# A change to a kernel

A Trainium2 kernel in raw Bass. Each change is traced through the code before it is run; then its result is given, and at the end why.

## The inputs

From the reference program:

~~~python
D_MODEL = 1024
BATCH = 1
SEQ = 1024
DEPTH = 2
N_MIXERS = 2
HEAD_DIM_A = 64
DIL_GROUPS = ((128, 1), (512, 4), (2048, 16))
HEADS_PER_GROUP_A = 6
N_HEADS_A = HEADS_PER_GROUP_A * len(DIL_GROUPS)
WIDTH_A = N_HEADS_A * HEAD_DIM_A
N_BUCKETS = 32
T5_MAX_DISTANCE = 1024
N_HEADS_B = 16
QK_NOPE_DIM = 64
QK_ROPE_DIM = 32
V_HEAD_DIM = 64
Q_LORA_RANK = 256
KV_LORA_RANK = 128
WIDTH_B = N_HEADS_B * V_HEAD_DIM
IN_B = Q_LORA_RANK + KV_LORA_RANK + QK_ROPE_DIM + WIDTH_B
ROPE_THETA = 10000.0
Q_BLOCK = 128
DEPTH_A = (DEPTH + N_MIXERS - 1) // N_MIXERS
DEPTH_B = DEPTH // N_MIXERS
DEEPNORM_ALPHA = (2.0 * DEPTH) ** 0.25
DEEPNORM_BETA = (8.0 * DEPTH) ** -0.25
LN_EPS = 1e-5
RMS_EPS = 1e-6
NEG_INF = -1e30
DA_HEADS = 4
DA_QK_DIM = 64
DA_V_DIM = 2 * DA_QK_DIM
DA_ROT_DIM = DA_QK_DIM // 4
ROPE_THETA_2 = 500000.0
RET_HEADS = 4
RET_QK_DIM = 32
RET_V_DIM = 2 * RET_QK_DIM
RET_THETA = 10000.0
RET_CHUNK = 128
POOL_GROUPS = 4
POOL_DIM = 64
IN_WIDTH = 2560
D_FF = 2816
def setup_inputs(seed=0):
    out = dict(first_inputs(seed))
    for name, value in second_inputs(seed + 1).items():
        if name != "x":
            out[name + "_2"] = value
    return out
def setup_inputs(seed=0):
    import zlib
    import numpy as np
    out = dict(_drawn_inputs(seed))
    spreads = {}
    factors = {'rel_bias': 8.0, 'ada_b': 8.0, 'b_q_norm': 8.0, 'b_w_uq': 7.866, 'b_kv_norm': 8.0}
    for name, (base, spread) in spreads.items():
        noise = np.random.default_rng([zlib.crc32(name.encode()), seed]).standard_normal(out[name].shape)
        drawn = base * np.exp(spread * noise) if base else spread * noise
        out[name] = __import__('jax').numpy.asarray(drawn.astype(out[name].dtype))
    for name, factor in factors.items():
        out[name] = (out[name] * factor).astype(out[name].dtype)
    return out
~~~

## The kernel

This version passes the check below. Parts that the changes do not touch are left out, as marked.

~~~python
import math
from contextlib import ExitStack
import numpy as np
import concourse.bass as bass
from concourse import mybir
F32 = mybir.dt.float32
F32R = mybir.dt.float32r
BF16 = mybir.dt.bfloat16
ALU = mybir.AluOpType
ACT = mybir.ActivationFunctionType
AXX = mybir.AxisListType.X
ALPHA = 4.0 ** 0.25
NS = 11
# ... lines 14 to 71 left out
class Signals:
# ... lines 73 to 75 left out
    def up(self, name, key=None, by=1):
        assert self.of.setdefault(name, self.program) == self.program, (name, self.of[name], self.program)
        self.n[name] = self.n.get(name, 0) + by
        self.value[name, key] = self.n[name]
        return self.sems.get(name), by
    def also(self, name, key):
        self.value[name, key] = self.n[name]
    def at(self, name, key=None):
        return (name, self.value[name, key]) if self.emitting else (name, self.value.get((name, key), 0))
    def last(self, name):
        return name, self.n.get(name, 0)
class Nothing:
    def then_inc(self, sem, by):
        return self
# ... lines 90 to 92 left out
    def wait_ge(self, name, value):
        if self.passed.get(name, 0) < value:
            self.passed[name] = value
            if self.e is not None:
                self.e.wait_ge(self.sig.sems[name], value)
    def matmul(self, *a, **k):
        return self.none if self.e is None else self.e.matmul(*a, **k)
    def transpose(self, *a):
        return self.none if self.e is None else self.e.transpose(*a)
    def activation(self, *a, **k):
        return self.none if self.e is None else self.e.activation(*a, **k)
    def tensor_copy(self, *a):
        return self.none if self.e is None else self.e.tensor_copy(*a)
    def tensor_tensor(self, *a):
        return self.none if self.e is None else self.e.tensor_tensor(*a)
# ... lines 108 to 137 left out
        self.next, self.holds, self.before = {}, {}, {}
# ... lines 139 to 143 left out
        self.before[key] = [self.holds[x] for x in b if x in self.holds]
# ... lines 145 to 152 left out
    def free(self, key, sem):
        self.owner[key] = sem
        return self.sig.up(sem, key)
# ... lines 156 to 166 left out
def blk(j):
    return slice(j * 128, j * 128 + 128)
# ... lines 169 to 192 left out
class Kernel:
    def __init__(self, nc, I, out):
        self.nc, self.I, self.out = nc, I, out
        self.S = Signals()
        self.B = Banks(self.S)
        self.W, self.wide = {}, {}
    def place(self, name, shape, dt, off):
        size = int(np.prod(shape[1:])) * (2 if dt == BF16 else 4)
        assert off % 32 == 0 and off + size <= self.end, (name, off, size, self.end)
        return self.nc.alloc_sbuf_tensor_at(name, list(shape), dt, offset=off)
    def layout(self):
        nc = self.nc
        off = (nc.sbuf_base + 31) // 32 * 32
        thi = off
        self.end = nc.sbuf_usable_end // 32 * 32
        self.thi = self.place("thi", [128, 9, 1024], F32R, off)
# ... lines 209 to 234 left out
        m = Region(self, off, off + 16384, "mod")
        mod = off
        self.gate = [m.new("g0", [128, 1024]), None]
        self.msh, self.msc = m.new("sh", [128, 1024]), m.new("sc", [128, 1024])
# ... lines 239 to 241 left out
        v = Region(self, mod + 4096, mod + 16384, "tp")
# ... lines 243 to 251 left out
        self.agh = self.place("da_gh", [128, 8, 384], F32R, mod + 4096)
        agst = self.place("da_gs", [128, 8, 384], F32, r.off)
        agl = r.new("gl", [128, 8, 384], F32R)
        self.agl, self.agst = [agl[:, k, :] for k in range(8)], [agst[:, k, :] for k in range(8)]
        self.amb = self.place("da_am", [128, 2, 512], F32, spare)
# ... lines 257 to 259 left out
        last = Region(self, small, r.off, "da2")
        self.abias2 = last.new("bias", [128, 6, 128])
        self.yb = [r.new(f"y{i}", [128, 396]) for i in range(2)] + [last.new("y2", [128, 396])]
# ... lines 263 to 278 left out
        self.kh = [r.new(f"kh{i}", [128, 1024], F32R) for i in range(2)]
        self.kl = [r.new(f"kl{i}", [128, 1024], F32R) for i in range(2)]
        b = r.off
        t = Region(self, b, self.end, "ml0")
        self.lat = t.new("lat", [128, 8, 512])
        t = Region(self, b, self.end, "ml1")
        self.ptl = [t.new(f"p{i}", [128, 4, 256], F32R) for i in range(2)]
# ... lines 286 to 298 stand in the diff
        self.bv = [[x[:, 4 * hf:4 * hf + 4, :] for hf in range(2)] for x in v] + [[four(self.thi[:, 7, half(hf)]) for hf in range(2)]]
        self.pth = [four(self.thi[:, 8, :]), self.place("ml5_p0", [128, 4, 256], F32R, mod)[:]]
        r = Region(self, gen, self.end, "mlo")
        z = r.new("z", [128, 8, 1024])
        lg, lb = self.place("mlo_lg", [128, 1024], F32, gen + 61440), self.place("mlo_lb", [128, 1024], F32, mod)
        r.off += 8192
        self.rows["b"] = dict(z=z, g1=lg, g2=lb, xr=[r.new(f"xr{i}", [128, 1024])[:] for i in range(2)],
                              hb=[r.new(f"hb{i}", [128, 1024])[:] for i in range(3)], gpre=self.msh, junk=self.msc)
        r = Region(self, mod, self.end, "c")
# ... lines 308 to 312 left out
        self.qk = self.place("c_qk", [128, 8, 512], F32, r.off - 16512)
        self.ctmp = self.tfl[:, 8, 512:1024].rearrange("p (a b) -> p a b", a=4)
        self.on = [self.rn[:, i, 256:512] for i in range(8)]
        s = Region(self, thi, thi + 4096, "r")
        s2 = Region(self, thi + 36864, thi + 36864 + 16384, "s")
# ... lines 318 to 327 left out
        self.it = [here.new(f"it{i}", [128, 512]) for i in range(2)]
# ... lines 329 to 332 left out
        hi, lo = self.w_off, self.w_off + NS * 2048
        self.p1 = [blocks(x) for x in (self.place("r_p0", [128, 1024], F32, spare)[:], self.tfi[:, 8, :],
                                       self.place("r_p2", [128, 1024], F32, hi + 8 * 2048)[:], self.tfl[:, 8, :])]
        self.p2 = [blocks(self.place("r_q0", [128, 1024], F32, lo + 8 * 2048)[:]), self.rn[:, :, 0:128]]
        self.aT = [[blocks(self.place(f"r_a{i}", [128, 512], F32, x + 10 * 2048)[:]) for i, x in enumerate((hi, lo))],
# ... lines 338 to 344 left out
        r = Region(self, mod, self.end, "m")
# ... lines 346 to 350 left out
        r = Region(self, mod, self.end, "f")
        self.th, self.tl, self.tw, self.tx = {}, {}, {}, {}
        for name, d in (("T1", self.tl), ("T4", self.tl), ("T1", self.th), ("T4", self.th), ("T3", self.tl),
                        ("T3", self.th), ("T2", self.tl), ("T2", self.th)):
            part = "l" if d is self.tl else "h"
            (self.tw if part == "l" else self.tx)[name] = self.place(f"f_{name}{part}w", [128, 4, 512], F32, r.off)
# ... lines 357 to 380 left out
            self.ps = ctx.enter_context(self.nc.psum_tensor("ps", [128, 8, 512], F32))
# ... lines 382 to 415 left out
        self.S.program = program
# ... lines 417 to 496 left out
    def split(self, pool, key):
        s, w = self.slot(key), self.wide[key]
        pool.wait_ge(*self.S.at(f"w{s}", key))
        pool.tensor_copy(self.whi[:, s, 0:w], self.wst[:, s, 0:w]).then_inc(*self.S.up("w_hi", key))
        pool.wait_ge(*self.S.at("w_hi", key))
        pool.tensor_tensor(self.wlo[:, s, 0:w], self.wst[:, s, 0:w], self.whi[:, s, 0:w],
                           ALU.subtract).then_inc(*self.S.up("w_lo", key))
    def pe_tiles(self, pe, st, nk, items, nb, ring, terms, wkey, ready, kready=None, after=None, amid=None):
        S, B = self.S, self.B
        sizes = nb if isinstance(nb, tuple) else (nb,) * -(-len(items) // nb)
        for g, size in enumerate(sizes):
# ... lines 508 to 512 left out
            for k in range(nk):
# ... lines 514 to 516 left out
                for it in group:
                    b = B.of((st, it))
                    out, three = terms(it, k, self.slot(key), b)
                    pe.wait_ge(*S.at("w_lo", key))
# ... lines 521 to 537 left out
    def nat(self, w, cols, act=None, out=None):
        hi, lo = act or (self.thi, self.tlo)
# ... lines 540 to 559 left out
    def act_hi(self, act, key, kt, n, j, after=()):
# ... lines 561 to 564 left out
        act.activation(self.thi[:, kt:kt + n, blk(j)], src, ACT.Copy).then_inc(*self.S.up("hi", key))
    def dve_lo(self, dve, key, kt, n, j):
        dve.wait_ge(*self.S.at("hi", key))
        src = self.ps[:, self.B.of(key), 0:128 * n].rearrange("p (a b) -> p a b", a=n)
        dve.tensor_tensor(self.tlo[:, kt:kt + n, blk(j)], src, self.thi[:, kt:kt + n, blk(j)].bitcast(F32),
                          ALU.subtract).then_inc(*self.B.free(key, "evac_v"))
# ... lines 571 to 573 left out
        S = self.S
# ... lines 575 to 584 left out
        S, B = self.S, self.B
# ... lines 586 to 594 left out
    def act_start(self, q):
        S, I = self.S, self.I
# ... lines 597 to 613 left out
        for h in range(2):
            q.wait_ge(*self.B.done(("col", h, 1)))
            for k in range(4 * h, 4 * h + 4):
                q.activation(self.thi[:, k, :], self.xT[:, k, :], ACT.Identity, scale=self.mc[:, 8 + k:9 + k],
                             bias=self.mc[:, k:k + 1]).then_inc(*S.up("hi", ("x", k)))
                q.activation(self.tfl[:, k, :], self.xT[:, k, :], ACT.Identity, scale=self.mc[:, 8 + k:9 + k],
                             bias=self.mc[:, k:k + 1]).then_inc(*S.up("x_mod", k))
    def act_x_copy(self, q, j):
        for h in range(2):
            key = ("xT", j, h)
            q.wait_ge(*self.S.at("turned", key))
            q.activation(self.xT[:, 4 * h:4 * h + 4, blk(j)],
                         self.ps[:, self.B.of(key), :].rearrange("p (a b) -> p a b", a=4), ACT.Copy).then_inc(
                *self.B.free(key, "evac_a"))
    def dve_start(self, q):
        S, B, ps = self.S, self.B, self.ps
# ... lines 630 to 637 left out
        q.tensor_copy(self.mc[:], ps[:, B.of("ab"), 0:16]).then_inc(*B.free("ab", "evac_v"))
        self.dve_ada0(q, 1, 0, range(8))
        def columns(h):
            for which in range(2):
# ... lines 642 to 644 left out
                q.stt(o, ps[:, B.of(col), 0:4], float(which), o, ALU.add, ALU.add).then_inc(*B.free(col, "evac_v"))
        def low(k):
            q.wait_ge(*S.at("x_mod", k))
            q.tensor_tensor(self.tlo[:, k, :], self.tfl[:, k, :], self.thi[:, k, :].bitcast(F32),
                            ALU.subtract).then_inc(*S.up("lo", ("x", k)))
# ... lines 650 to 659 left out
    def dve_weigh(self, q, acc, w, k, key, first):
        S, c = self.S, self.cc[:, k:k + 1]
        if first:
            q.tensor_scalar(acc, w, c, None, ALU.mult).then_inc(*S.up("m_use", key))
        else:
            q.stt(acc, w, c, acc, ALU.mult, ALU.add).then_inc(*S.up("m_use", key))
        q.wait_ge(*S.at("m_use", key))
    def dve_ada0(self, q, h, which, steps):
        S = self.S
# ... lines 669 to 678 left out
        S, B = self.S, self.B
        key = ("gsum", h)
# ... lines 681 to 685 left out
    def dve_gate_sum(self, q, h):
        key = ("gsum", h)
        q.wait_ge(*self.S.at("tile", key))
        q.tensor_copy(self.gate[0][:, half(h)], self.ps[:, self.B.of(key), :]).then_inc(*self.B.free(key, "evac_v"))
# ... lines 690 to 718 left out
    def sp_second(self, sp, g):
        S, I = self.S, self.I
# ... lines 721 to 746 left out
        S, B = self.S, self.B
# ... lines 748 to 755 left out
        S, n, k = self.S, x // 8 - 2, x % 8
# ... lines 757 to 763 left out
    def dve_second(self, q, n):
        S, B = self.S, self.B
# ... lines 766 to 770 left out
        q.stt(row, self.ps[0:1, B.of(("ar", n)), :], 1.0 if n // 2 == 1 else 0.0, row, ALU.add, ALU.add).then_inc(
            *B.free(("ar", n), "evac_v"))
    def pool_dilated(self, q):
        S = self.S
# ... lines 775 to 785 left out
        S, B, ps = self.S, self.B, self.ps
# ... lines 787 to 879 left out
    def pe_eighth(self, q, key, g, k, rows, whi, wlo):
# ... lines 881 to 884 left out
        hi, lo = self.thi[:, plane(g, k), rows], self.tlo[:, plane(g, k), rows]
        q.matmul(out, hi, whi, start=(k == 0), stop=False)
        q.matmul(out, hi, wlo, start=False, stop=False)
        return q.matmul(out, lo, whi, start=False, stop=(k == 7))
    def pe_values(self, q, g, t, k):
        S = self.S
# ... lines 891 to 893 left out
        ins = self.pe_eighth(q, (("av", g), t), g, k, v_rows(g, t), self.whi[:, s, 0:384], self.wlo[:, s, 0:384])
# ... lines 895 to 901 left out
        S = self.S
        q.wait_ge(*S.at("gw_lo", (g, k)))
        ins = self.pe_eighth(q, (("ag", g), j), g, k, blk(j), self.agh[:, k, :], self.agl[k])
# ... lines 905 to 931 left out
        S, B, ps = self.S, self.B, self.ps
# ... lines 933 to 937 left out
        for it in items_T(3, 4):
# ... lines 939 to 997 left out
        key = (("av", g), t)
# ... lines 999 to 1003 left out
        S, B, ps = self.S, self.B, self.ps
        key = ("at", g, u)
        b = B.of(key)
        sem = "evac_v" if u % 2 else "evac_a"
# ... lines 1008 to 1019 left out
    def dve_dilated(self, q, g):
        S, B, ps = self.S, self.B, self.ps
        if g == 0:
            q.wait_ge(*S.at("ld_tb"))
            for n in range(3):
                q.wait_ge(*S.at("tile", ("tb", n)))
                q.stt(self.mk[:, n, :], ps[0:6, B.of(("tb", n)), :], 8.0, self.mk[:, n, :], ALU.mult,
                      ALU.add).then_inc(*B.free(("tb", n), "evac_v"))
        else:
            q.wait_ge(*S.at("pv", ("a", g - 1, 47)))
        for n, it in enumerate(items_T(3, 4)):
# ... lines 1031 to 1037 left out
            q.tensor_copy(*self.scatter_T(self.ak, g, *it, B.of(key))).then_inc(*B.free(key, "evac_v"))
        n = (256, 320, 128)[g]
        for i in range(48 + 4):
            if i < 48:
# ... lines 1042 to 1058 left out
                q.tensor_tensor_reduce(self.sb[i % 3][:, 0:w], ps[:, B.of(key), 0:w], bv, -0.125, 3.0e38, ALU.add, ALU.min,
                                       self.row_stats(g, j)[:, h:h + 1]).then_inc(*B.free(key, "evac_v"))
# ... lines 1061 to 1066 left out
            if i > 0 and i % 6 == 0:
# ... lines 1068 to 1070 left out
                q.stt(a, a, 1.0, ps[:, B.of(key), 0:384], ALU.add, ALU.mult).then_inc(*B.free(key, "evac_v"))
# ... lines 1072 to 1095 left out
        S = self.S
# ... lines 1097 to 1107 left out
    def dve_combine(self, q, i):
        S = self.S
        def tt(o, a, b, op, key=None):
            q.tensor_tensor(o, a, b, op).then_inc(*S.up("v_seq", key))
            q.wait_ge(*S.last("v_seq"))
# ... lines 1113 to 1117 left out
        if (i - 7) % 6 == 0 and 0 <= j < 8:
# ... lines 1119 to 1125 left out
            q.tensor_tensor(e, wide(m), sa[:, :, 0:6], ALU.subtract).then_inc(*S.up("y_less", j))
        j = (i - 8) // 6
        if (i - 8) % 6 == 0 and 0 <= j < 8:
# ... lines 1129 to 1135 left out
            q.wait_ge(*S.last("v_seq"))
# ... lines 1137 to 1148 left out
        S = self.S
# ... lines 1150 to 1157 left out
    TAIL = {"a": 3, "b": 5, "m": 3, "f": 3}
# ... lines 1159 to 1164 left out
    def rows_at(self, st, t):
        last = self.TAIL[self.kind(st)]
        return [(t - n, n) for n in range(last, -1, -1) if 0 <= t - n < 8 and (n < last or t - n < self.LATE[self.kind(st)] and st != ("f", 1))]
    def low_last(self, st, rows):
        last = self.TAIL[self.kind(st)]
# ... lines 1170 to 1190 left out
        for key in self.following(st)[:self.EARLY[self.kind(st)]]:
# ... lines 1192 to 1234 left out
    def pe_row(self, q, st, j, n, last=False):
# ... lines 1236 to 1264 left out
    def act_row(self, q, st, j, n):
        S, r, kind = self.S, self.rows[st], self.kind(st)
# ... lines 1267 to 1289 left out
        elif kind in "mf" and n == 0:
            if kind == "m":
                q.wait_ge(*self.B.done((("out", st, 1), j)))
            else:
                q.wait_ge(*S.at("evac_v", (("fin", st[1]), j, 1)))
# ... lines 1295 to 1306 left out
    def act_rms(self, q, r, z, ss, sd, key):
        S = self.S
        q.activation(r["junk"][:], z, ACT.Square, accum_out=ss).then_inc(*S.up("a_seq"))
        q.wait_ge(*S.last("a_seq"))
        q.activation(sd, ss, ACT.Sqrt, scale=1.0 / 1024, bias=self.eps[1e-6]).then_inc(*S.up("row_sd", key))
    def act_out(self, q, st):
        S, I, r, kind = self.S, self.I, self.rows[st], self.kind(st)
# ... lines 1314 to 1330 left out
        for h in range(2):
            for t in range(8):
                if kind == "m":
                    key = (("out", st, h), t)
                    q.wait_ge(*S.at("tile", key))
                    q.activation(r["z"][:, t, half(h)], self.ps[:, self.B.of(key), :], ACT.Copy).then_inc(
# ... lines 1337 to 1343 left out
    def dve_row(self, q, st, j, n):
        S, r, kind = self.S, self.rows[st], self.kind(st)
# ... lines 1346 to 1352 left out
        if kind in "ab" and n == 0:
            q.wait_ge(*self.B.done((("out", st, 1), j)))
            q.wait_ge(*S.at(xrs, (st, j)))
            q.stt(z, xr, ALPHA, z, ALU.mult, ALU.add).then_inc(*S.up("row_x", (st, j)))
# ... lines 1357 to 1359 left out
            q.wait_ge(*S.last("v_seq"))
            q.bn_aggr(self.stat(j, 12, 2), self.stat(j, 0, 12)).then_inc(*S.up("row_mv", (st, j)))
        elif kind in "ab" and n == 1:
            q.wait_ge(*S.at("row_sd", (st, j)))
            q.reciprocal(self.stat(j, 15), self.stat(j, 14)).then_inc(*S.up("v_seq"))
            q.wait_ge(*S.last("v_seq"))
            q.stt(self.stat(j, 16), self.stat(j, 12), -1.0, self.stat(j, 15), ALU.mult, ALU.mult).then_inc(
                *S.up("row_nb", (st, j)))
        elif kind == "a" and n == 2:
            if j in self.POOL_SCALES:
                q.wait_ge(*S.at("row_m", (st, j)))
            else:
# ... lines 1372 to 1374 left out
                q.tensor_tensor(h, z, self.msc[:], ALU.mult).then_inc(*S.up("row_mv2", (st, j)))
                q.wait_ge(*S.at("row_mv2", (st, j)))
            q.tensor_tensor(h, h, self.msh[:], ALU.add).then_inc(*S.up("row_h", (st, j)))
        elif (kind == "b" and n == 4) or (kind in "mf" and st != ("f", 1) and n == 2):
            q.wait_ge(*S.at("row_sd", ("pre", st, j)))
            q.reciprocal(self.stat(j, 19), self.stat(j, 18)).then_inc(*S.up("v_seq"))
            q.wait_ge(*S.last("v_seq"))
# ... lines 1382 to 1385 left out
        elif kind in "mf" and n == 1:
            q.wait_ge(*S.at("row_sd", ("post", st, j)))
            q.reciprocal(self.stat(j, 2), self.stat(j, 1)).then_inc(*S.up("v_seq"))
            q.wait_ge(*S.last("v_seq"))
            q.wait_ge(*S.at("ld_gain", st))
            q.stt(z, z, self.stat(j, 2), r["g1"][:], ALU.mult, ALU.mult).then_inc(*S.up("v_seq"))
            q.wait_ge(*S.last("v_seq"))
            q.wait_ge(*S.at(xrs, (st, j)))
            q.tensor_tensor(z, z, xr, ALU.add).then_inc(*S.up("row_z", (st, j)))
            q.wait_ge(*S.at("row_z", (st, j)))
    def dve_out(self, q, st):
        S, r, kind = self.S, self.rows[st], self.kind(st)
        if kind == "a":
            q.wait_ge(*self.S.at("ld_gain", st))
            q.wait_ge(*S.at("ld_ada", 1))
            q.tensor_tensor(self.lt[:], r["g2"][:], self.msc[:], ALU.mult).then_inc(*S.up("v_seq"))
            q.wait_ge(*S.last("v_seq"))
            q.tensor_tensor(self.msh[:], self.msh[:], self.lt[:], ALU.add)
            q.tensor_tensor(self.msc[:], self.msc[:], r["g1"][:], ALU.mult).then_inc(*S.up("mod_a"))
            q.wait_ge(*S.at("mod_a"))
        for h in range(2):
            for t in range(8):
                if kind in "ab":
                    key = (("out", st, h), t)
                    q.wait_ge(*S.at("tile", key))
                    q.tensor_tensor(r["z"][:, t, half(h)], self.ps[:, self.B.of(key), :], self.gate["ab".index(kind)][:, half(h)],
                                    ALU.mult).then_inc(*self.B.free(key, "evac_v"))
# ... lines 1413 to 1418 left out
    def pool_row(self, q, st, j, n):
        S, r, kind = self.S, self.rows[st], self.kind(st)
        z, h = r["z"][:, j, :], r["hb"][j % len(r["hb"])]
        if kind == "a" and n == 2 and j in self.POOL_SCALES:
# ... lines 1423 to 1426 left out
            q.tensor_tensor(h, z, self.msc[:], ALU.mult).then_inc(*S.up("row_m", (st, j)))
        elif (kind == "a" and n == 3) or (kind == "b" and n == 2):
# ... lines 1429 to 1432 left out
            q.tensor_tensor(z, z, r["g1"][:], ALU.mult).then_inc(*S.up("p_seq"))
            q.wait_ge(*S.last("p_seq"))
            q.tensor_tensor(z, z, r["g2"][:], ALU.add).then_inc(*S.up("row_zp", (st, j)))
# ... lines 1436 to 1453 left out
        S = self.S
# ... lines 1455 to 1472 left out
    def act_latent(self, q):
        S, B, I, ps = self.S, self.B, self.I, self.ps
        def evac(j):
            q.wait_ge(*S.at("tile", ("lat", j)))
            q.activation(self.lat[:, j, 0:416], ps[:, B.of(("lat", j)), 0:416], ACT.Copy).then_inc(*B.free(("lat", j), "evac_a"))
        def squares(j):
            x = self.lat[:, j, :]
            q.wait_ge(*B.done(("lat", j)))
            q.activation(self.bjk[:, 0:256], x[:, 0:256], ACT.Square, accum_out=self.lstat(j, 0)).then_inc(*S.up("a_seq"))
            q.activation(self.bjk[:, 256:384], x[:, 256:384], ACT.Square, accum_out=self.lstat(j, 1)).then_inc(*S.up("a_seq"))
            q.wait_ge(*S.last("a_seq"))
            q.activation(self.lstat(j, 2), self.lstat(j, 0), ACT.Sqrt, scale=1.0 / 256, bias=self.eps[1e-6])
            q.activation(self.lstat(j, 3), self.lstat(j, 1), ACT.Sqrt, scale=1.0 / 128, bias=self.eps[1e-6]).then_inc(
                *S.up("lat_sd", j))
        def out(j):
            b = B.of(("lt", j))
            q.wait_ge(*S.at("turned", ("lt", j)))
            if j == 0:
# ... lines 1491 to 1498 stand in the diff
        q.wait_ge(*S.at("row_x", ("a", 7)))
        for j in range(4):
            evac(j)
        self.tails(self.act_row, q, "a", (7,))
        q.dma_start(self.qg, I["b_q_norm"][0].partition_broadcast(128)).then_inc(*S.up("ld_gain", "lat", 16))
        q.dma_start(self.kg, I["b_kv_norm"][0].partition_broadcast(128)).then_inc(*S.up("ld_gain", "lat", 16))
        q.dma_start(self.msh[:], I["k_qtab"]).then_inc(*S.up("ld_qtab", None, 16))
# ... lines 1506 to 1515 left out
        for h in range(2):
            for n in range(2):
                for j in range(4 * n, 4 * n + 4):
# ... lines 1519 to 1525 left out
                    if h == 1:
                        q.wait_ge(*B.done((("bg", 0), j)))
                        q.dma_start(self.tfl[:, 1:5, blk(j)], staged).then_inc(*S.up(f"ld_g{j}", None, 16))
# ... lines 1529 to 1531 left out
    def dve_latent(self, q):
        S, B, ps = self.S, self.B, self.ps
        t4 = [self.btmp[:, i, :] for i in range(4)]
        def scale(j):
# ... lines 1536 to 1539 left out
            q.wait_ge(*S.last("v_seq"))
            q.wait_ge(*S.at("ld_gain", "lat"))
            q.stt(x[:, 0:256], x[:, 0:256], self.lstat(j, 4), self.qg, ALU.mult, ALU.mult)
            q.stt(x[:, 256:384], x[:, 256:384], self.lstat(j, 5), self.kg, ALU.mult, ALU.mult)
            q.wait_ge(*S.at("ld_rope"))
            self.rotate(q, x[:, 384:400], x[:, 400:416], self.rope[:, j, 0, :], self.rope[:, j, 1, :], t4)
            q.tensor_copy(x[:, 416:448], x[:, 384:416])
            q.memset(x[:, 448:512], 0.0).then_inc(*S.up("lat_done", j))
        def out(j):
            b = B.of(("lt", j))
            q.wait_ge(*S.at("hi", ("lt", j)))
# ... lines 1551 to 1559 stand in the diff
                            ALU.subtract).then_inc(*B.free(("lt", j), "evac_v"))
        self.tails(self.dve_row, q, "a")
        for j in range(4):
            scale(j)
        for j in range(4):
            out(j)
# ... lines 1566 to 1569 left out
    def rotate(self, q, x1, x2, co, si, t):
        S = self.S
        def step(o, a, b, op):
            q.tensor_tensor(o, a, b, op).then_inc(*S.up("v_seq"))
        step(t[0], x1, si, ALU.mult)
        step(t[1], x2, si, ALU.mult)
        q.wait_ge(*S.last("v_seq"))
        step(x1, x1, co, ALU.mult)
        step(x2, x2, co, ALU.mult)
        q.wait_ge(*S.last("v_seq"))
        step(x1, x1, t[1], ALU.subtract)
        step(x2, x2, t[0], ALU.add)
        q.wait_ge(*S.last("v_seq"))
    def sp_heads(self, sp):
        uq, ukv = self.I["b_w_uq"][0], self.I["b_w_ukv"][0]
        for h in range(16):
            pieces = []
# ... lines 1587 to 1593 stand in the diff
    def pool_heads(self, q):
        S = self.S
        for h in range(2):
            self.split(q, ("head", h))
        for piece in self.first_pieces():
            self.pool_piece_lo(q, *piece)
        for i in range(128 + 7):
# ... lines 1601 to 1609 left out
            if i >= 6 and i % 2 == 0 and i < 134:
# ... lines 1611 to 1613 left out
                q.wait_ge(*S.last("b_gate"))
                q.wait_ge(*S.last("w_lo"))
                q.wait_ge(*S.last("lo_p"))
# ... lines 1617 to 1619 left out
            if 3 <= i < 131:
# ... lines 1621 to 1624 left out
                if h == 0:
                    q.wait_ge(*S.at(f"ld_g{j}"))
                q.tensor_scalar(g, g, self.bstat(u, 2), None, ALU.mult).then_inc(*S.up("b_gate", u))
    def head_out(self, p):
        h, n = p // 4, p % 4
        r = slice(64 * (h % 2), 64 * (h % 2) + 64)
        y = self.tfl[r, h // 2, :].rearrange("p (i s) -> p s i", s=8)[:, 2 * n:2 * n + 2, :]
        return y, self.ot[p % 2][r, :], r
    def pieces(self, h):
        return [("q", 0), ("k", 0), ("q", 1), ("k", 1)] + ([None, None, ("v", 0), ("v", 1)] if h % 2 == 0 else [])
    def piece_at(self, i):
        h = i // 8 + 1
        p = self.pieces(h)[i % 8] if 0 <= i < 120 and i % 8 < len(self.pieces(h)) else None
        return p and (h, *p)
    def first_pieces(self):
        return [(0, *p) for p in self.pieces(0) if p]
    def pe_piece(self, q, h, what, hf):
        S, B = self.S, self.B
        w = ("head", h)
        s = self.slot(w)
        key = ("piece", h, what, hf)
# ... lines 1646 to 1648 left out
        q.wait_ge(*S.at("w_lo", w))
# ... lines 1650 to 1659 left out
        elif what == "k":
            c = slice(256, 384)
# ... lines 1662 to 1664 left out
        else:
            c = slice(384, 512)
# ... lines 1667 to 1672 left out
        if (what, hf) == self.pieces(h)[-1]:
            S.also("tile", ("w", w))
    def act_piece(self, q, h, what, hf):
        S, B = self.S, self.B
        key, x, r = ("piece", h, what, hf), h % 2, half(hf)
        p = self.ps[:, B.of(key), :]
        if what == "q":
# ... lines 1680 to 1691 stand in the diff
                if h + n >= 3:
                    q.wait_ge(*S.at("pv", ("b", 4 * (h + n - 3) + 3)))
                ins = q.activation(self.bv[(h + n) % 3][hf][:, :, 0:64], p.rearrange("p (a b) -> p a b", a=4)[:, :, 64 * n:64 * n + 64],
                                   ACT.Copy)
            ins.then_inc(*S.up("hi", key))
    def dve_piece(self, q, h, what, hf):
        S, B = self.S, self.B
        key, x, r = ("piece", h, what, hf), h % 2, half(hf)
        p = self.ps[:, B.of(key), :]
        if what == "q":
            q.wait_ge(*S.at("tile", key))
            q.wait_ge(*S.at("ld_qtab"))
# ... lines 1704 to 1710 stand in the diff
                *B.free(key, "evac_v"))
        else:
            q.wait_ge(*S.at("hi", key))
            for n in range(2):
                v = self.bv[(h + n) % 3][hf]
                ins = q.tensor_tensor(v[:, :, 64:128], p.rearrange("p (a b) -> p a b", a=4)[:, :, 64 * n:64 * n + 64],
                                      v[:, :, 0:64].bitcast(F32), ALU.subtract)
            ins.then_inc(*B.free(key, "evac_v"))
    def pool_piece_lo(self, q, h, what, hf):
        if what != "q":
# ... lines 1721 to 1728 stand in the diff
            self.pe_piece(q, *piece)
        for i in range(128 + 4):
            if i >= 5 and i % 2 == 1:
                p = (i - 5) // 2
                h, n = p // 4, p % 4
# ... lines 1734 to 1737 left out
                q.wait_ge(*S.at("b_gate", 2 * p + 1))
# ... lines 1739 to 1752 left out
            if i < 128:
# ... lines 1754 to 1756 left out
                b = B.take(key, "s2")
                for event in B.freed(key):
                    q.wait_ge(*event)
                for hf in range(2):
                    q.wait_ge(*S.at("lo_p", ("hq", h, hf)))
# ... lines 1762 to 1770 stand in the diff
    def bstat(self, i, n, w=1):
        return self.sm[:, 192 + i % 8 * 4 + n:192 + i % 8 * 4 + n + w]
    Y_ORDER = [(kt, hf) for hf in range(2) for kt in range(8)]
    def act_heads(self, q):
        S, B, ps = self.S, self.B, self.ps
# ... lines 1776 to 1779 left out
        for i in range(128 + 4):
            if i % 2 == 1:
                self.act_head_exp(q, i - 1)
            if i >= 5 and i % 2 == 1:
# ... lines 1784 to 1788 left out
                q.activation(o, ps[r:r + 64, B.of(("bo", p)), :], ACT.Copy).then_inc(*S.up("b_half", p))
            if 3 <= i < 131:
# ... lines 1791 to 1793 left out
                for n in range(2):
                    key = ("bt", u, n)
                    q.wait_ge(*S.at("turned", key))
                    q.activation(self.pth[n][:, :, u % 2 * 128:u % 2 * 128 + 128],
                                 ps[:, B.of(key), :].rearrange("p (a b) -> p a b", a=4), ACT.Copy).then_inc(*S.up("hi", key))
# ... lines 1799 to 1803 left out
        for kt, hf in self.Y_ORDER:
            q.wait_ge(*S.at("b_y", 4 * (2 * kt + 1) + 3))
            q.wait_ge(*S.at("qk", ("b", 127)) if kt < 4 else S.at("turned", ("bt", 127, 1)) if kt < 7 else S.at("pv", ("b", 59)))
            q.activation(self.thi[:, kt, half(hf)], self.tfl[:, kt, half(hf)], ACT.Copy).then_inc(*S.up("hi", ("by", kt, hf)))
    def act_head_exp(self, q, u):
        S, B = self.S, self.B
        if 0 <= u < 128:
            b = B.of(("bs", u))
            q.wait_ge(*S.at("b_max", u))
            if u == 3:
                for j in range(8):
                    q.wait_ge(*S.at(f"ld_g{j}"))
# ... lines 1816 to 1820 left out
    def dve_heads(self, q):
        S, B, ps = self.S, self.B, self.ps
        for p in self.first_pieces():
            self.dve_piece(q, *p)
        for i in range(128 + 4):
            if i >= 5 and i % 2 == 1:
# ... lines 1827 to 1829 left out
                q.tensor_tensor(o[:, 0:256], ps[r, B.of(("bo", p)), 0:256], o[:, 0:256], ALU.add).then_inc(
                    *B.free(("bo", p), "evac_v"))
            if 3 <= i < 131:
                u = i - 3
                if u == 0:
                    for j in range(8):
                        q.wait_ge(*S.at(f"ld_g{j}"))
                for n in range(2):
                    key, r = ("bt", u, n), slice(u % 2 * 128, u % 2 * 128 + 128)
                    q.wait_ge(*S.at("hi", key))
                    q.tensor_tensor(self.ptl[n][:, :, r], ps[:, B.of(key), :].rearrange("p (a b) -> p a b", a=4),
                                    self.pth[n][:, :, r].bitcast(F32), ALU.subtract).then_inc(*B.free(key, "evac_v"))
# ... lines 1842 to 1854 left out
        for kt, hf in self.Y_ORDER:
            q.wait_ge(*S.at("hi", ("by", kt, hf)))
            q.tensor_tensor(self.tlo[:, kt, half(hf)], self.tfl[:, kt, half(hf)], self.thi[:, kt, half(hf)].bitcast(F32),
                            ALU.subtract).then_inc(*S.up("lo", ("by", kt, hf)))
    def sp_mix(self, sp, l):
        S, win, prev = self.S, self.I["w_in_2"][l], self.before_mix(l)
# ... lines 1861 to 1898 left out
        S = self.S
# ... lines 1900 to 1909 left out
        S, B = self.S, self.B
# ... lines 1911 to 1932 left out
    def pe_fill(self, q, l, n, second, steps):
        S, B = self.S, self.B
        key = ("fill", l, n)
# ... lines 1936 to 1940 left out
        for k in steps:
            w = ("c", l, 4, k)
            s = self.slot(w)
            q.wait_ge(*S.at("w_lo", w))
# ... lines 1945 to 1964 left out
        S, B, ps = self.S, self.B, self.ps
        key = ("fill", l, n)
# ... lines 1967 to 1977 left out
    def act_mix(self, q, l):
        S, B, I, ps = self.S, self.B, self.I, self.ps
        prev = self.before_mix(l)
        def evac(n, j, dst):
            key = (("c", l, n), j)
            q.wait_ge(*S.at("tile", key))
            q.activation(dst, ps[:, B.of(key), 0:dst.shape[-1]], ACT.Copy).then_inc(*B.free(key, "evac_a"))
# ... lines 1985 to 2032 left out
    def dve_mix(self, q, l):
        S, B = self.S, self.B
# ... lines 2035 to 2074 left out
        q.wait_ge(*S.last("v_seq"))
# ... lines 2076 to 2080 left out
        S, B = self.S, self.B
        key = ("lam", l)
# ... lines 2083 to 2088 left out
    def dve_lam(self, q, l):
        S, t = self.S, self.lamt
        q.wait_ge(*S.at("ld_lam", l))
        q.tensor_tensor(t[0:64, 4:5], t[0:64, 4:5], t[0:64, 5:6], ALU.mult).then_inc(*S.up("v_seq"))
        q.wait_ge(*S.last("v_seq"))
        q.tensor_tensor(t[0:64, 5:6], t[0:64, 6:7], t[0:64, 7:8], ALU.mult).then_inc(*S.up("lam_prod", l))
    def dve_lam_sum(self, q, l):
        S, B, t = self.S, self.B, self.lamt
        q.wait_ge(*B.done(("lam", l)))
        q.tensor_tensor(t[:, 2:3], t[:, 1:2], t[:, 0:1], ALU.subtract).then_inc(*S.up("v_seq"))
        q.wait_ge(*S.last("v_seq"))
        q.tensor_scalar(t[:, 2:3], t[:, 2:3], -(0.8 - 0.6 * math.exp(-0.3 * l)), None, ALU.add).then_inc(*S.up("lam", l))
# ... lines 2101 to 2104 left out
    def sp_borrow(self, sp, l):
        S, I = self.S, self.I
# ... lines 2107 to 2135 left out
        S, B, ps = self.S, self.B, self.ps
# ... lines 2137 to 2169 left out
        S, B, ps = self.S, self.B, self.ps
# ... lines 2171 to 2194 left out
    def act_diff(self, q, l):
        S, B, ps = self.S, self.B, self.ps
        for i in range(3, 32 + 4):
            if i < 32:
                self.act_exp(q, l, i)
            if i in self.WINDOWS:
# ... lines 2201 to 2204 left out
                q.activation(self.thi[:, 6 + m, half(hf)], ps[:, B.of(key), :], ACT.Copy, scale=self.psc[:, m:m + 1]).then_inc(
# ... lines 2206 to 2212 left out
            if 3 <= i < 35:
# ... lines 2214 to 2220 left out
                q.activation(self.aT[u % 2][0][:, 0:w, :], ps[:, B.of(key), 0:128 * w].rearrange("p (a b) -> p a b", b=128), ACT.Copy).then_inc(*B.free(key, "evac_a"))
            if 4 <= i < 36:
# ... lines 2223 to 2227 left out
                q.activation(self.co[:, j, h, :], ps[:, B.of(key), 0:128], ACT.Copy, scale=self.cstat(u, 6)).then_inc(
                    *B.free(key, "evac_a"))
                q.wait_ge(*B.done(key))
                q.wait_ge(*S.last("a_seq"))
# ... lines 2232 to 2242 left out
        S, B, ps = self.S, self.B, self.ps
# ... lines 2244 to 2263 left out
        S, B, ps = self.S, self.B, self.ps
# ... lines 2265 to 2323 left out
        S = self.S
# ... lines 2325 to 2338 left out
        S, B, ps = self.S, self.B, self.ps
# ... lines 2340 to 2374 left out
        S, B, ps = self.S, self.B, self.ps
# ... lines 2376 to 2391 left out
        S, B, ps = self.S, self.B, self.ps
# ... lines 2393 to 2406 left out
            q.tensor_tensor(self.it[a][:], ps[:, B.of(key), :], self.dec[:], ALU.mult).then_inc(*B.free(key, "evac_v"))
# ... lines 2408 to 2413 left out
                q.tensor_tensor(self.um[:], ps[:, B.of(key), 0:256], self.blkm[:], ALU.mult).then_inc(*B.free(key, "evac_v"))
# ... lines 2415 to 2432 left out
        S = self.S
# ... lines 2434 to 2442 left out
        S = self.S
# ... lines 2444 to 2467 left out
        S, B = self.S, self.B
        key = ("win", l, m, hf)
# ... lines 2470 to 2503 left out
    def sp_mlp(self, sp, l):
        S, wu = self.S, self.I["w_up_2"][l]
        for m in range(2):
            for kk in range(4):
                pieces = []
# ... lines 2509 to 2552 left out
        S = self.S
# ... lines 2554 to 2562 left out
        S = self.S
# ... lines 2564 to 2570 left out
    def split_slot(self, pool, s, key, hi=True):
        h, lo, raw = self.wslot(s)
        if hi:
            pool.tensor_copy(h, raw).then_inc(*self.S.up("w_hi", key))
            pool.wait_ge(*self.S.at("w_hi", key))
        pool.tensor_tensor(lo, raw, h.bitcast(F32), ALU.subtract).then_inc(*self.S.up("w_lo", key))
    def pool_mlp(self, q, l):
        S = self.S
        for key in self.following(("m", l))[self.EARLY["m"]:]:
# ... lines 2580 to 2613 left out
        S, B, ps = self.S, self.B, self.ps
# ... lines 2615 to 2620 left out
        for hf in range(2):
            for m in range(2):
                self.pe_tiles(q, ("up", l, m), 8, [(0, hf), (1, hf)], 2, "up0", plain, lambda k: ("up", l, m, k // 2), ready)
# ... lines 2624 to 2628 left out
    def pe_block(self, q, l, m):
        S, B = self.S, self.B
# ... lines 2631 to 2634 left out
        for role, x, b in self.PRODUCTS:
# ... lines 2636 to 2645 left out
            hi, lo, _ = self.wslot(slots[role])
# ... lines 2647 to 2655 left out
        S, B, ps = self.S, self.B, self.ps
# ... lines 2657 to 2705 left out
        S, B, I, ps = self.S, self.B, self.I, self.ps
# ... lines 2707 to 2773 left out
        S, slots = self.S, self.up_slots(l, m)
# ... lines 2775 to 2779 left out
        S, tile = self.S, 22 * s + m
# ... lines 2781 to 2803 left out
        S, B, ps = self.S, self.B, self.ps
# ... lines 2805 to 2836 left out
            q.stt(t[:], u[:, 1:1025], self.cw[:, 1, tile:tile + 1], t[:], ALU.mult, ALU.add).then_inc(*S.up("v_seq"))
# ... lines 2838 to 2849 left out
            q.tensor_tensor(self.u2, ps[:, B.of(key), :], self.m1, ALU.add).then_inc(*B.free(key, "evac_v"))
# ... lines 2851 to 2868 left out
            q.tensor_tensor(self.ua[:, 514:1026], ps[:, B.of(key), :], self.u2, ALU.add).then_inc(*B.free(key, "evac_v"))
# ... lines 2870 to 2872 left out
            q.tensor_tensor(self.ub[:, 2:514], ps[:, B.of(key), :], self.u2, ALU.add).then_inc(*B.free(key, "evac_v"))
# ... lines 2874 to 2909 left out
                q.tensor_copy(z[:, j, half(h)], ps[:, B.of(key), :]).then_inc(*B.free(key, "evac_v"))
# ... lines 2911 to 2922 left out
        S, slots = self.S, self.up_slots(l, m)
# ... lines 2924 to 2947 left out
def declare(nc, inputs):
# ... lines 2949 to 2952 left out
    I = {n: nc.dram_tensor("in_" + n, list(a.shape), mybir.dt.from_np(a.dtype), kind="ExternalInput").ap()
# ... lines 2954 to 2965 left out
~~~

## The check

Each version is built for the chip and then run in the instruction-level simulator with its race detector on. The run must end, and the outputs must be finite and agree with the reference within bounds. A version can fail by a data race, a semaphore race, a deadlock, NaN or inf, wrong values, a read of memory that it has not written, or a refusal by the build. The simulator fills memory that was never written with NaN and refuses most reads of bytes that still belong to an earlier tile.

## Change 1, to the kernel above

~~~diff
--- before.py
+++ after.py
@@ -286,13 +286,16 @@
         last = t.new("e3", [128, 1024])
         t = Region(self, b + 16384, self.end, "ml2")
         self.btmp = t.new("tmp", [128, 4, 16])
-        self.bjk, self.qg, self.kg = self.msc[:, 384:768], self.msc[:, 0:256], self.msc[:, 256:384]
+        self.bjk = self.place("ml2_jk", [128, 384], F32, mod + 81920)
+        self.qg, self.kg = self.msc[:, 0:256], self.msc[:, 256:384]
         t = Region(self, b + 16384, self.end, "ml3")
         v = [t.new(f"v{i}", [128, 8, 128], F32R) for i in range(2)]
         t = Region(self, spare, spare + 4096, "ml4")
         self.ot = [t.new(f"o{i}", [128, 512]) for i in range(2)]
         self.qs = self.place("ml5_qs", [128, 512], F32, mod + 8192)
-        self.qh, self.ql = [self.thi[:, 2 * i, :] for i in range(2)], [self.thi[:, 2 * i + 1, :] for i in range(2)]
+        self.q1, self.q2 = [self.thi[:, 2 * i, :] for i in range(2)], [self.thi[:, 2 * i + 1, :] for i in range(2)]
+        self.q3 = self.place("ml5_q3", [128, 1024], F32R, b + 12288)
+        self.k3 = self.place("ml5_k3", [128, 512], F32R, mod + 10240)
         self.bp = [self.tfi[:, 4 + i, :] for i in range(3)] + [last[:]]
         def four(x):
             return x.rearrange("p (a b) -> p a b", a=4)
@@ -1491,8 +1494,8 @@
                 for i in range(8):
                     q.wait_ge(*S.at(f"st{i}", "a"))
             kr = ps[64:128, b, 384:512]
-            q.activation(self.kh[0][64:128, blk(j)], kr, ACT.Copy)
-            q.activation(self.kh[1][64:128, blk(j)], kr, ACT.Copy)
+            q.activation(self.kl[0][64:128, blk(j)], kr, ACT.Copy)
+            q.activation(self.kl[1][64:128, blk(j)], kr, ACT.Copy)
             q.activation(self.cqh[:, :, blk(j)], ps[:, b, 0:256].rearrange("p (a b) -> p a b", a=2), ACT.Copy)
             q.activation(self.ckh[:, 0, blk(j)], ps[:, b, 256:384], ACT.Copy).then_inc(*S.up("hi", ("lt", j)))
         self.tails(self.act_row, q, "a", (5, 6))
@@ -1551,9 +1554,9 @@
             if j == 0:
                 for i in range(8):
                     q.wait_ge(*S.at(f"st{i}", "a"))
-            kr = ps[64:128, b, 384:512]
-            for i in range(2):
-                q.tensor_tensor(self.kl[i][64:128, blk(j)], kr, self.kh[i][64:128, blk(j)].bitcast(F32), ALU.subtract)
+            kr, krh = ps[64:96, b, 384:512], self.kl[0][64:96, blk(j)].bitcast(F32)
+            for r in (64,) if j < 4 else (0, 32):
+                q.tensor_tensor(self.k3[r:r + 32, blk(j % 4)], kr, krh, ALU.subtract)
             q.tensor_tensor(self.cql[:, :, blk(j)], ps[:, b, 0:256].rearrange("p (a b) -> p a b", a=2),
                             self.cqh[:, :, blk(j)].bitcast(F32), ALU.subtract)
             q.tensor_tensor(self.ckl[:, 0, blk(j)], ps[:, b, 256:384], self.ckh[:, 0, blk(j)].bitcast(F32),
@@ -1587,7 +1590,7 @@
             for k in range(2):
                 r = uq[blk(k), h * 96:h * 96 + 96]
                 pieces += [(k * 128, r), (k * 128 + 96, r[:, 80:96]), (k * 128 + 112, r[:, 64:80])]
-            pieces.append((256, ukv[:, h * 128:h * 128 + 128]))
+            pieces += [(256, ukv[:, h * 128:h * 128 + 64]), (320, ukv[:, h * 128:h * 128 + 64])]
             if h % 2 == 0:
                 pieces += [(384, ukv[:, h * 128 + 64:h * 128 + 128]), (448, ukv[:, h * 128 + 192:h * 128 + 256])]
             self.load(sp, ("head", h), pieces)
@@ -1680,12 +1683,13 @@
             q.wait_ge(*B.done(key))
             if h >= 2:
                 q.wait_ge(*S.at("qk", ("b", 8 * (h - 2) + 7)))
-            q.activation(self.qh[x][:, r], self.qs[:], ACT.Copy).then_inc(*S.up("hi", key))
+            q.activation(self.q1[x][0:64, r], self.qs[0:64, :], ACT.Copy)
+            q.activation(self.q2[x][0:96, r], self.qs[0:96, :], ACT.Copy).then_inc(*S.up("hi", key))
         elif what == "k":
             q.wait_ge(*S.at("tile", key))
             if h >= 2:
                 q.wait_ge(*S.at("qk", ("b", 8 * (h - 2) + 7)))
-            q.activation(self.kh[x][0:64, r], p[0:64, :], ACT.Copy).then_inc(*S.up("hi", key))
+            q.activation(self.kh[x][:, r], p, ACT.Copy).then_inc(*S.up("hi", key))
         else:
             q.wait_ge(*S.at("tile", key))
             for n in range(2):
@@ -1704,7 +1708,9 @@
             if (h, hf) != (0, 0):
                 q.wait_ge(*S.at("hi", ("piece", h if hf else h - 1, what, 1 - hf)))
                 q.wait_ge(*S.at("lo_p", ("hq", h if hf else h - 1, 1 - hf)))
-            q.tensor_tensor(self.qs[:], p, self.msh[:, r], ALU.mult).then_inc(*B.free(key, "evac_v"))
+            q.tensor_tensor(self.qs[:], p, self.msh[:, r], ALU.mult).then_inc(*S.up("v_seq"))
+            q.wait_ge(*S.last("v_seq"))
+            q.tensor_tensor(self.qs[64:96, :], self.qs[64:96, :], self.qs[96:128, :], ALU.add).then_inc(*B.free(key, "evac_v"))
         elif what == "k":
             q.wait_ge(*S.at("hi", key))
             q.tensor_tensor(self.kl[x][0:64, r], p[0:64, :], self.kh[x][0:64, r].bitcast(F32), ALU.subtract).then_inc(
@@ -1721,8 +1727,16 @@
             return
         key, x, r = ("piece", h, "q", hf), h % 2, half(hf)
         q.wait_ge(*self.S.at("hi", key))
-        q.tensor_tensor(self.ql[x][:, r], self.qs[:], self.qh[x][:, r].bitcast(F32), ALU.subtract).then_inc(
-            *self.S.up("lo_p", ("hq", h, hf)))
+        q.tensor_tensor(self.q1[x][64:128, r], self.qs[0:64, :], self.q1[x][0:64, r].bitcast(F32), ALU.subtract)
+        q.tensor_tensor(self.q2[x][96:128, r], self.qs[64:96, :], self.q2[x][64:96, r].bitcast(F32), ALU.subtract)
+        if h == 1 and hf == 0:
+            for j in range(8):
+                q.wait_ge(*self.S.at(f"ld_g{j}"))
+        q.tensor_copy(self.q_third(h)[:, r], self.qs[64:96, :]).then_inc(*self.S.up("lo_p", ("hq", h, hf)))
+    def third(self, h):
+        return slice(32 * (h % 2), 32 * (h % 2) + 32)
+    def q_third(self, h):
+        return (self.q3 if h else self.thi[:, 7, :])[self.third(h), :]
     def pe_heads(self, q):
         S, B, ps = self.S, self.B, self.ps
         for piece in self.first_pieces():
@@ -1762,9 +1776,10 @@
                     q.wait_ge(*B.done(("piece", h, "k", hf)))
                 for c in range(2):
                     o, r = ps[:, b + c, :], half(c)
-                    q.matmul(o, self.qh[x][:, blk(j)], self.kh[x][:, r], start=True, stop=False)
-                    q.matmul(o, self.qh[x][:, blk(j)], self.kl[x][:, r], start=False, stop=False)
-                    ins = q.matmul(o, self.ql[x][:, blk(j)], self.kh[x][:, r], start=False, stop=True)
+                    q.matmul(o, self.q1[x][:, blk(j)], self.kh[x][:, r], start=True, stop=False)
+                    q.matmul(o, self.q2[x][:, blk(j)], self.kl[x][:, r], start=False, stop=False)
+                q.matmul(ps[:, b, :], self.q2[x][64:96, blk(j)], self.k3[64:96, :], start=False, stop=True)
+                ins = q.matmul(ps[:, b + 1, :], self.q_third(h)[:, blk(j)], self.k3[self.third(h), :], start=False, stop=True)
                 ins.then_inc(*S.up("qk", ("b", i)))
             if self.piece_at(i):
                 self.pe_piece(q, *self.piece_at(i))
~~~

### Trace

1. The hunks, in order.
- Layout: `bjk` moves from `msc[:, 384:768]` to its own tensor at `mod + 81920`. `qh`/`ql` become `q1`/`q2` on the same `thi` planes 0 to 3. New are `q3` [128, 1024] at `b + 12288` and `k3` [128, 512] at `mod + 10240`, both F32R.
- `act_latent.out`: the rope key goes to `kl[0..1][64:128]` instead of `kh`.
- `dve_latent.out`: the rope low part goes to `k3` rows 64:96 (j < 4) or rows 0:32 and 32:64 (j ≥ 4), columns `blk(j % 4)`.
- `sp_heads`: columns 256:384 of the slot hold the 64 k-nope weight columns twice.
- `act_piece`: q goes to `q1[0:64]` and `q2[0:96]`; k goes to all 128 rows of `kh`.
- `dve_piece`: an added add of `qs[96:128]` into `qs[64:96]`; `v_seq`, then `evac_v`.
- `pool_piece_lo`: two subtracts, waits on `ld_g{j}`, a copy to `q_third(h)`; `lo_p`.
- `pe_heads`: four matmuls become six into banks `b`, `b + 1`; `qk`.

2. Does the algebra still give the score? Write n for nope, r for rope, h and l for high and low.
- `q1` = [qn_h; qn_l] and `kh` = [kn_h; kn_h], because the weights are doubled. The product is qn_h·kn_h + qn_l·kn_h.
- `q2` = [qn_h (0:64); qr_h (64:96); qr_l (96:128)] and `kl` = [kn_l; kr_h; kr_h]. `q.tensor_copy(x[:, 416:448], x[:, 384:416])` doubles the rope key, so PSUM rows 64:96 and 96:128 both hold it. The product is qn_h·kn_l + qr_h·kr_h + qr_l·kr_h.
- The last term qr_h·kr_l: keys 0..511 come from j = 0..3, in `k3[64:96]`, and meet `q2[64:96]` in bank `b`. Keys 512..1023 come from j = 4..7, in rows 0:32 and 32:64, and meet `q_third(h)` at rows `32*(h%2)` in bank `b + 1`.
- The old code summed rows 64:96 and 96:128 of `qs` through the contraction against the doubled key. The new add forms that sum first.
The terms are complete.

3. Addresses. `mod + 8192` holds `qs`, 2048 bytes, ending at `mod + 10240`. `k3` takes 2048 bytes to `mod + 12288`. `msh` spans `mod + 4096` to `mod + 8192` and `msc` spans `mod + 8192` to `mod + 12288`. `qg` and `kg` are `msc[:, 0:384]`, 1536 bytes, ending at `mod + 9728`. The old `bjk` ran from `mod + 9728` to `mod + 11264`, over the first half of `k3`, which explains the move. `k3` is clear of `qg` and `kg`. It shares bytes with `msc[:, 512:1024]`, read by the rows of stage "a". In `dve_latent`, `self.tails(self.dve_row, q, "a")` comes before `out`, and `out` at j = 0 waits on `st{i}` for all eight rows. The owner of `mod + 81920` is not printed.

4. `q3` at `b + 12288`, 4096 bytes. In region "ml1", `ptl` takes 2 × 4096 bytes, `b` to `b + 8192`, and `e3` takes the next 4096 if no unprinted line stands between, so `q3` fills the gap up to `b + 16384`. It lies over `lat` rows 6 and 7 (2048 bytes each). The first write is h = 1, hf = 0, behind all eight `ld_g{j}` waits, the same waits that guard `ptl` and `e3`. Head 0 uses `thi[:, 7, :]` rows 0:32, which is also `bv[2]`. `bv[2]` is first written for h + n = 2, so in the v piece of h = 2, at i = 14 and 15. That copy waits on its `tile`, a PE event later than `qk` ("b", 7), and the Trainium skill, "PSUM — Partial Sum Buffer", states that matmuls complete in program order. The read of head 0 ends first.

5. Reuse of `q3` rows between heads h − 2 and h. Pool waits on `hi` for the piece, and ACT raises it only after `qk` ("b", 8(h−2)+7). For h = 3 that is `qk` 15, the last reader of rows 32:64 for head 1. The same chain covers `q1[64:128]` and `q2[96:128]`. `qs` is rewritten only after `hi` and `lo_p` of the previous piece, and `evac_v` now rides on the add, which follows `q.wait_ge(*S.last("v_seq"))`. These orders hold.

6. Is each new operand legal? The DVE add reads `self.qs[64:96, :]` and `self.qs[96:128, :]`. Both inputs are in SBUF, with start partitions 64 and 96. The Trainium skill, "VectorE: DVE Perf Modes", says that the compiler back end compares the start partitions of the SBUF inputs of `tensor_tensor` and refuses the instruction with NCC_IBIR297 when they differ. They differ here, at the first q piece (h = 0, hf = 0) and at every later one. The same page names this form as one side of a hang on trn2. The check builds for the chip before simulating, so this instruction is met at the build.

7. The other operands against that rule.
- `dve_latent.out`: `kr` is in PSUM and `krh` in SBUF, both starting at 64; only one SBUF input. The output starts at 64, 0 or 32.
- Pool: `qs[0:64]` with `q1[0:64]` start together at 0, and `qs[64:96]` with `q2[64:96]` at 64. The outputs start at 64 and 96, and the copy moves rows 64:96 to 0 or 32. Whether Pool may shift partitions between input and output in this way, the Trainium skill does not say.
- Matmuls: `q2[64:96]` with `k3[64:96]` both start at 64; `q_third(h)` with `k3[third(h)]` both start at 0 or 32. The pairs match.

8. PSUM. Per unit, `start=True` clears bank `b`, then bank `b + 1`, separately, so the later accumulations find their bits set. The two 32-row matmuls use different row tiles (64 against 0 or 32) and different banks, which is the purpose of the split `k3` layout. One question stays open: the 32-row matmul into `b` follows a full-array write to `b` two instructions earlier, and the one into `b + 1` follows likewise, with no wait. The Trainium skill, "PSUM — Partial Sum Buffer", records the collision for different row tiles of one tiling mode; these pairs mix modes. A bank conflict report is possible, not certain.

9. Weighing. The values, the aliasing of `k3` and `q3`, and the semaphore chains close in steps 2 to 5, apart from the unprinted neighbour of `bjk`. The add of `qs[96:128]` into `qs[64:96]` has two SBUF inputs with different start partitions, independent of schedule and met before any run. It ranks above the possible bank conflict of step 8 and the open Pool partition shift of step 7. The forecast is a refusal by the build.

Verdict before the run: the build refuses it (chance of passing: 17 in 100).

### Result

The version failed with a data race.

~~~text
RaceCondition: Serialization hazard (Pool instruction with Q7 core 4 writing SBUF partitions 64-79 then Pool instruction with Q7 core 0 writing SBUF partitions 64-79): the earlier instruction is Pool instruction #304 and engine Pool is only synchronized with Pool instructions through #303 when the current instruction issues; two Q7 cores both reading, or both writing, the same 16 SBUF partitions at the same time can corrupt data and hang the Pool engine (seen on trn2 hardware). Make the Pool engine wait for the earlier instruction's completion before it issues the current one.
Earlier instruction:
I-36235 :  PL TensorTensor wait:S[w_hi]>=116 out=[dt.float32r@wlo_54_set+2560:[[5632, 128], [1, 384]]] in=[dt.float32@wst_55_set+2560:[[5632, 128], [1, 384]], dt.float32r@whi_53_set+2560:[[5632, 128], [1, 384]]] op=AluOpType.subtract  update:S[w_lo]++1
Current instruction:
I-36237 :  PL TensorTensor wait:S[hi]>=57 out=[dt.float32r@thi_49_set+589824:[[9216, 64], [1, 512]]] in=[dt.float32@ml5_qs_123_set:[[512, 64], [1, 512]], dt.float32@thi_49_set:[[9216, 64], [1, 512]]] op=AluOpType.subtract 
~~~

## Trying a fix

The message pairs Pool #304, the 384-column `w_lo` subtract in `split`, with the subtract into `q1[x][64:128]`. Cores count from each operand's start: the split writes partitions 64-79 with core 4, the new subtract with core 0. It waits only for `hi` >= 57; Pool knows its own work through #303, by `w_hi` >= 116. The changed `q1` line set this off. The same slip recurs: that subtract writes 96-127 with cores 2 and 3, the `q2` subtract with cores 0 and 1; afterwards a full-height split or gate multiply reads 64-95 with cores 4 and 5, against cores 0 and 1 in the copy. A repair must wait for `w_lo` and `b_gate` before the group, between its subtracts, and for `lo_p` after it. `pool_piece_lo` covers every caller.

~~~diff
--- before.py
+++ after.py
@@ -1728,5 +1728,9 @@
         key, x, r = ("piece", h, "q", hf), h % 2, half(hf)
         q.wait_ge(*self.S.at("hi", key))
-        q.tensor_tensor(self.q1[x][64:128, r], self.qs[0:64, :], self.q1[x][0:64, r].bitcast(F32), ALU.subtract)
+        q.wait_ge(*self.S.last("w_lo"))
+        q.wait_ge(*self.S.last("b_gate"))
+        q.tensor_tensor(self.q1[x][64:128, r], self.qs[0:64, :], self.q1[x][0:64, r].bitcast(F32),
+                        ALU.subtract).then_inc(*self.S.up("p_seq"))
+        q.wait_ge(*self.S.last("p_seq"))
         q.tensor_tensor(self.q2[x][96:128, r], self.qs[64:96, :], self.q2[x][64:96, r].bitcast(F32), ALU.subtract)
         if h == 1 and hf == 0:
@@ -1734,4 +1738,5 @@
                 q.wait_ge(*self.S.at(f"ld_g{j}"))
         q.tensor_copy(self.q_third(h)[:, r], self.qs[64:96, :]).then_inc(*self.S.up("lo_p", ("hq", h, hf)))
+        q.wait_ge(*self.S.at("lo_p", ("hq", h, hf)))
     def third(self, h):
         return slice(32 * (h % 2), 32 * (h % 2) + 32)
~~~

Every change of core mapping around the three Pool instructions now has a completion wait. The second subtract and the copy use cores 0 and 1 on the same input rows and write different rows, so no wait is needed between them. All new waits name earlier Pool work, so they add no cycle; `p_seq` grows by 32. Remaining risks are faults the first one hid: the unprinted owner of `bjk`'s bytes, the reuse of `thi` plane 7, and the mixed row tiles in one PSUM bank. Chance of passing: 71 in 100.

The patched version passed the check.

The run confirms that these waits together clear the reported race and that the build takes the version, which was not run on a chip. No hunk was tested alone. The patch cures the fault and keeps the change, giving up the overlap of neighbouring Pool work at these points. The `b_gate` wait and "Every change of core mapping" rest partly on left-out lines: the operands of the gate and the Pool work beside it are not printed.

## Why change 1 failed

The rule that decides the case comes from the message: two Q7 cores must not both write, or both read, the same 16 partitions at once. The Trainium skill, "GPSIMD Engine Reference", says that consecutive Pool instructions do not hold the cores together. The old subtract kept inputs and output on the same 128 partitions, so each core stayed on its own 16. On a chip the outcome depends on whether the two cores meet in time; the failing version was not run on one.

The trace in hindsight. Step 7 saw the shift, "The outputs start at 64 and 96", asked only whether it is legal, and left it open. No step looked at the Pool neighbours, although `pool_heads` prints `split` directly before `pool_piece_lo`. Step 5, "These orders hold", covered the cross-engine waits and the DVE's own `v_seq` wait, but no order between one Pool instruction and the next. Step 9's statement that the semaphore chains close is false for the order between Pool instructions. It then ranked the add above the Pool partition shift, which is where the version failed, and its forecast of a refusal by the build was wrong.

Step 6 assumed "this instruction is met at the build". The build accepted it, although the Trainium skill, "VectorE: DVE Perf Modes", describes refusal NCC_IBIR297. The patched version keeps that add, and no run on a chip tested its hang risk. It also keeps the matmuls of step 8, which the check did not report.

Step 1, "four matmuls become six", is false: there are six before and six after. In step 8 the last full-array write to `b` stands three instructions earlier, not two.

To carry over. When two Pool instructions both read, or both write, the same 16 partitions, find the core that each uses there, counted from the start partition of that operand. Where the cores differ, check that Pool waits for the completion of the earlier instruction before it issues the later one, even where the tensors differ.
